# A change to a kernel

A Trainium2 kernel in Tile. Each change is traced through the code before it is run; then its result is given, and at the end why.

## The inputs

From the reference program:

~~~python
D_MODEL = 2048
BATCH = 1
SEQ = 512
DEPTH = 1
CTX_LEN = 256
GRID_W = 64
D_MIX = D_MODEL
D_FOURIER = D_MIX // 4
N_FGROUPS = 4
FG_DIM = D_FOURIER // N_FGROUPS
D_SSD = D_MIX - D_FOURIER
SSD_HEAD_DIM = 64
SSD_HEADS = D_SSD // SSD_HEAD_DIM
SSD_GROUPS = 4
HEADS_PER_GROUP = SSD_HEADS // SSD_GROUPS
D_STATE = 128
D_CONV = 5
CONV_DIM = D_SSD + 2 * SSD_GROUPS * D_STATE
CHUNK = 128
D_IN_PROJ = D_FOURIER + D_SSD + CONV_DIM + 2 * SSD_HEADS
D_FF = 4 * D_MODEL
EPS = 1e-6
kernel_name = 'hybrid_fnet_ssd_dit_trunk'
_drawn_inputs = setup_inputs
def setup_inputs(seed: int = 0) -> dict:
    key = jax.random.key(seed)
    ks = jax.random.split(key, 24)
    f32 = jnp.float32
    nrm = lambda k, shape, s: jax.random.normal(k, shape, f32) * s
    u_dt = jax.random.uniform(ks[12], (DEPTH, 2, SSD_HEADS), f32)
    dt0 = jnp.exp(u_dt * (np.log(0.1) - np.log(0.001)) + np.log(0.001)).astype(f32)
    dt_bias = dt0 + jnp.log(-jnp.expm1(-dt0))
    return {
        'x': nrm(ks[0], (BATCH, SEQ, D_MODEL), 1.0),
        'c': nrm(ks[1], (BATCH, D_MODEL), 1.0),
        'ctx': nrm(ks[2], (BATCH, CTX_LEN, D_MODEL), 1.0),
        'c_ctx': nrm(ks[3], (D_MODEL,), 1.0),
        'w_ada': nrm(ks[4], (DEPTH, D_MODEL, 6 * D_MODEL), 0.5 * D_MODEL ** -0.5),
        'b_ada': nrm(ks[5], (DEPTH, 6 * D_MODEL), 0.02),
        'g_mix': 1.0 + nrm(ks[6], (DEPTH, D_MODEL), 0.02),
        'w_in': nrm(ks[7], (DEPTH, D_MODEL, D_IN_PROJ), D_MODEL ** -0.5),
        'conv_w': nrm(ks[8], (DEPTH, D_CONV, CONV_DIM), D_CONV ** -0.5),
        'conv_b': nrm(ks[9], (DEPTH, CONV_DIM), 0.02),
        'dt_bias': dt_bias,
        'a_log': jnp.log(jax.random.uniform(ks[10], (DEPTH, 2, SSD_HEADS), f32, 1.0, 16.0)),
        'd_skip': 1.0 + nrm(ks[11], (DEPTH, SSD_HEADS), 0.1),
        'g_ssd_norm': 1.0 + nrm(ks[13], (DEPTH, D_SSD), 0.02),
        'w_fourier': nrm(ks[14], (DEPTH, N_FGROUPS, FG_DIM, FG_DIM), FG_DIM ** -0.5),
        'w_out': nrm(ks[15], (DEPTH, D_MIX, D_MODEL), D_MIX ** -0.5),
        'g_mlp': 1.0 + nrm(ks[16], (DEPTH, D_MODEL), 0.02),
        'w_mlp1': nrm(ks[17], (DEPTH, D_MODEL, D_FF), D_MODEL ** -0.5),
        'w_mlp2': nrm(ks[18], (DEPTH, D_FF, D_MODEL), D_FF ** -0.5),
        'g_final': 1.0 + nrm(ks[19], (D_MODEL,), 0.02),
    }
def setup_inputs(seed=0):
    import zlib
    import numpy as np
    out = dict(_drawn_inputs(seed))
    spreads = {}
    factors = {'ctx': 5.314,
     'c_ctx': 5.732,
     'g_mix': 7.429,
     'conv_b': 7.465,
     'd_skip': 35.752,
     'g_ssd_norm': 23.375,
     'g_mlp': 6.397,
     'g_final': 8.479}
    for name, (base, spread) in spreads.items():
        noise = np.random.default_rng([zlib.crc32(name.encode()), seed]).standard_normal(out[name].shape)
        drawn = base * np.exp(spread * noise) if base else spread * noise
        out[name] = __import__('jax').numpy.asarray(drawn.astype(out[name].dtype))
    for name, factor in factors.items():
        out[name] = (out[name] * factor).astype(out[name].dtype)
    return out
~~~

## The kernel

This version passes the check below.

~~~python
from contextlib import ExitStack
import concourse.bass as bass
import concourse.tile as tile
from concourse import mybir
from concourse._compat import with_exitstack
F32 = mybir.dt.float32
F32R = mybir.dt.float32r
AF = mybir.ActivationFunctionType
ALU = mybir.AluOpType
PSUM = bass.MemoryType.PSUM
DRAM = bass.MemoryType.DRAM
P = 128
D = 2048
KT = D // P
L = 512
LC = 256
NCH = L // P
NCC = LC // P
NG = 4
HG = 6
NH = NG * HG
FF = 8192
FC = 8
NFC = FF // P // FC
EPS = 1e-6
HALF = 1024
NL = L // 2 + 1
SLAB_IN = 944
NZ0 = 3
KNAT = 16
NSB = 15
BGS = 2
NBG = 4
NBZ = 8
SHARED = [(16 + k, 0) for k in range(2, 14)]
NZ1 = 9
N1S = 6
V_BADA = 0
V_GMIX = 96
V_GMLP = 112
V_GFIN = 128
V_GSSD = 144
V_DSK = 156
V_CW = 168
V_CB = 268
V_DTB = 288
V_N = 289
T_Z, T_X, T_B, T_C = 0, 12, 24, 28
@with_exitstack
def tile_hybrid_trunk(ctx, tc, xT, ctxT, cvec, ccol, vec, alog, w_ada, w_adr, w_ins, w_zs, w_in, w_dt, w_f, w_o, w_1s, w_1, w_2,
                      cst, sel_d, dft, cw_d, out):
    nc = tc.nc
    v = nc.vector
    s = nc.scalar
    te = nc.tensor
    const = ctx.enter_context(tc.tile_pool(name="const", bufs=1))
    big = ctx.enter_context(tc.tile_pool(name="big", bufs=16))
    dram = ctx.enter_context(tc.tile_pool(name="dram", bufs=1, space=DRAM))
    psa = ctx.enter_context(tc.tile_pool(name="psa", bufs=3, space=PSUM))
    psb = ctx.enter_context(tc.tile_pool(name="psb", bufs=5, space=PSUM))
    w_stack = ExitStack()
    pools = {}
    def open_weights(nraw, nsplit):
        pools["wp"] = w_stack.enter_context(tc.tile_pool(name="wp", bufs=nraw))
        pools["ws"] = w_stack.enter_context(tc.tile_pool(name="ws", bufs=nsplit))
    def acc(n=L):
        return psa.tile([P, L], F32, name="acc")[:, :n]
    def bank():
        return psb.tile([P, 512], F32, name="bank")
    def raw_tile():
        return pools["wp"].tile([P, HALF], F32, name="wraw")
    def load_split(src, n, b=None):
        with tc.high_priority():
            raw = raw_tile()[:, :n]
            hi = pools["ws"].tile([P, HALF], F32R, name="whi")[:, :n]
            lo = pools["ws"].tile([P, HALF], F32R, name="wlo")[:, :n]
            rv = raw if b is None else raw.rearrange("p (a b) -> p a b", b=b)
            nc.sync.dma_start(out=rv, in_=src)
            s.copy(hi, raw)
            v.tensor_sub(lo, raw, hi.bitcast(F32))
        if b is None:
            return hi, lo
        return hi.rearrange("p (a b) -> p a b", b=b), lo.rearrange("p (a b) -> p a b", b=b)
    def mm3(ps, a, b, first, last):
        te.matmul(ps, a[0], b[0], start=first, stop=False)
        te.matmul(ps, a[1], b[0], start=False, stop=False)
        te.matmul(ps, a[0], b[1], start=False, stop=last)
    def product(ps, src, x, cuts=(8, 16)):
        k0 = 0
        nk = len(x)
        for k1 in cuts:
            w = load_split(src[:, k0:k1], (k1 - k0) * src.shape[2], src.shape[2])
            for k in range(k0, k1):
                mm3(ps, (w[0][:, k - k0], w[1][:, k - k0]), x[k], k == 0, k == nk - 1)
            k0 = k1
    def big_pair():
        return big.tile([P, L], F32R, name="bh"), big.tile([P, L], F32R, name="bl")
    vt = const.tile([P, V_N], F32, name="vt")
    nc.sync.dma_start(out=vt, in_=vec)
    cstt = const.tile([P, 5, P], F32, name="cstt")
    ident, k_gt, k_lt, k_le, k_ge = (cstt[:, i] for i in range(5))
    ones = const.tile([P, P], F32, name="ones")
    v.memset(ones, 1.0)
    eps = const.tile([P, 1], F32, name="eps")
    v.memset(eps, EPS)
    mod = const.tile([P, 96], F32, name="mod")
    modc = const.tile([P, 32], F32, name="modc")
    part, partc = mod[:, 32:64], mod[:, 64:96]
    s1 = const.tile([P, KT], F32, name="s1")
    s1c = const.tile([P, KT], F32, name="s1c")
    s2 = const.tile([P, KT], F32, name="s2")
    cs = const.tile([P, KT], F32, name="cs")
    rstd_c = const.tile([P, LC], F32, name="rstd_c")
    def vcol(i):
        return vt[:, i:i + 1]
    def both_tables():
        return tc.keep_in_program_order(s.preload_act_table_set("natural_log_exp_and_others"))
    def issue_behind(ins, first):
        tc.add_manual_dep(ins.ins, first.ins.name,
                          mybir.DependencyInfo(mybir.DependencyClass.NoSync, mybir.DependencyReason.DATA),
                          reason="table set")
    def rstd_of(dst, ps, n, inv, pool, tags=("rs_m", "rs_t")):
        m = pool.tile([P, L], F32, name=tags[0])[:, :n]
        t = pool.tile([P, L], F32, name=tags[1])[:, :n]
        tables = both_tables()
        issue_behind(s.activation(t, ps, AF.Ln, bias=eps, scale=inv), tables)
        v.tensor_scalar(m, ps, inv, EPS, ALU.mult, ALU.add)
        s.activation(dst, t, AF.Exp, scale=-0.5)
        v.tensor_mul(t, dst, dst)
        v.scalar_tensor_tensor(t, m, -0.5, t, ALU.mult, ALU.mult)
        v.scalar_tensor_tensor(dst, t, 1.5, dst, ALU.add, ALU.mult)
    def modulate(hi, lo, src, rstd, scale, shift, tmp):
        v.scalar_tensor_tensor(tmp, src, scale, rstd, ALU.mult, ALU.mult)
        s.activation(hi, tmp, AF.Identity, bias=shift)
        v.scalar_tensor_tensor(lo, tmp, shift, hi.bitcast(F32), ALU.add, ALU.subtract)
    def ada_half(ch, hf, *sums):
        a = ara.tile([P, HALF], F32, name="araw")
        nc.sync.dma_start(out=a, in_=w_ada[ch, :, hf * HALF:(hf + 1) * HALF])
        for i, (dst, half, cond) in enumerate(sums):
            o = a if i == len(sums) - 1 else pools["ws"].tile([P, HALF], F32R, name="whi").bitcast(F32)
            first, last = vcol(V_BADA + ch), half[:, ch:ch + 1]
            v.tensor_tensor_reduce(o, a, cond[:, hf * HALF:(hf + 1) * HALF], 1.0, last if hf else first,
                                   ALU.mult, ALU.add, dst[:, ch:ch + 1] if hf else last)
    def spread(dst, i):
        for h in range(2):
            row = ara.tile([P, HALF], F32, name="araw")[:1]
            nc.sync.dma_start(out=row, in_=cvec[i:i + 1, h * HALF:(h + 1) * HALF])
            for j in range(2):
                ps = bank()
                te.matmul(ps, ones[:1], row[:, j * L:(j + 1) * L], start=True, stop=True)
                s.activation(dst[:, h * HALF + j * L:h * HALF + (j + 1) * L], ps, AF.Silu)
    def ada_rest(ci, pool, pool1):
        held = {}
        def step(k2):
            if k2 == 0:
                held["a"] = pool1.tile([P, 512], F32, name="adacc")
            a = held["a"]
            w = pool.tile([P, 2, 512], F32, name="araw")
            nc.sync.dma_start(out=w, in_=w_adr[ci - 8, k2])
            for j in range(2):
                k = 2 * k2 + j
                if k == 0:
                    v.tensor_scalar(a, w[:, j], cs[:, 0:1], None, ALU.mult)
                else:
                    v.scalar_tensor_tensor(a, w[:, j], cs[:, k:k + 1], a, ALU.mult, ALU.add)
            if k2 == 7:
                pt = bank()
                for j in range(4):
                    te.matmul(pt[:, 2 * j:2 * j + 2], a[:, j * P:(j + 1) * P], ones[:, 0:2], start=True, stop=True)
                sl = slice(ci * 4, ci * 4 + 4)
                v.tensor_add(mod[:, sl], pt[:, 0:8].rearrange("p (a b) -> p a b", b=2)[:, :, 0], vt[:, sl])
        return [lambda k2=k2: step(k2) for k2 in range(8)]
    smp_stack = ExitStack()
    smp = smp_stack.enter_context(tc.tile_pool(name="smp", bufs=1, side="right"))
    dt = smp.tile([P, 6, 2 * NH], F32, name="dt")
    dta = smp.tile([P, 6, 2 * NH], F32, name="dta")
    sdt = smp.tile([P, 6, 2 * NH], F32, name="sdt")
    dec = smp.tile([P, 6, 2 * NH], F32, name="dec")
    na = smp.tile([P, 2 * NH], F32, name="na")
    preh = smp.tile([56, L], F32R, name="preh")
    prel = smp.tile([56, L], F32R, name="prel")
    sel = smp.tile([56, 12, P], F32R, name="sel")
    open_weights(3, 2)
    ada_stack = ExitStack()
    ara1 = ada_stack.enter_context(tc.tile_pool(name="ara1", bufs=1))
    ara = ada_stack.enter_context(tc.tile_pool(name="ara", bufs=6))
    ccl = ara1.tile([P, 2 * HALF], F32, name="ccl")
    z_d = [dram.tile([P, L], F32, name=f"z{i}") for i in range(NZ1)]
    u_d = [dram.tile([P, L], F32, name=f"u{i}") for i in range(4)]
    y_d = [dram.tile([P, L], F32, name=f"y{i}") for i in range(13)]
    h_d = [[dram.tile([P, HG * 64], F32, name=f"h{d}{g}") for g in range(NG)] for d in range(2)]
    def dt_finish(ps, n, c0, pool, tags=("dtr", "dts")):
        r = pool.tile([48, L], F32, name=tags[0])[:, :n]
        s.activation(r, ps, AF.Identity, bias=vt[:48, V_DTB:V_DTB + 1])
        pt = bank()
        m = n // P
        w = m * 48
        for c in range(m):
            te.transpose(pt[:, c * 48:(c + 1) * 48], r[:, c * P:(c + 1) * P], ident[:48, :48])
        tmp = pool.tile([P, 4, NCH * 48], F32, name=tags[1])
        y, e, q, p = (tmp[:, i, :w] for i in range(4))
        v.tensor_copy(y, pt[:, :w])
        v.scalar_tensor_tensor(e, y, -1.0, y, ALU.mult, ALU.max)
        s.activation(e, e, AF.Exp, scale=-1.0)
        v.tensor_scalar(q, e, 2.0, None, ALU.add)
        v.reciprocal(q, q)
        v.tensor_mul(e, e, q)
        v.tensor_mul(q, e, e)
        v.tensor_scalar(p, q, 1.0 / 15, None, ALU.mult)
        for i in (13, 11, 9, 7, 5, 3):
            v.scalar_tensor_tensor(p, p, 1.0 / i, q, ALU.add, ALU.mult)
        v.scalar_tensor_tensor(p, p, 1.0, e, ALU.add, ALU.mult)
        v.tensor_scalar(y, y, 0.0, None, ALU.max)
        sl = slice(c0, c0 + m)
        def flat(t):
            return t[:, sl].rearrange("p a b -> p (a b)")
        v.scalar_tensor_tensor(flat(dt), p, 2.0, y, ALU.mult, ALU.add)
        v.tensor_mul(dta[:, sl], dt[:, sl], na.unsqueeze(1).broadcast_to([P, m, 48]))
        pd = bank()
        for c in range(m):
            te.matmul(pd[:, c * 48:c * 48 + 24], k_gt, dta[:, c0 + c, 0:24], start=True, stop=True)
            te.matmul(pd[:, c * 48 + 24:c * 48 + 48], k_lt, dta[:, c0 + c, 24:48], start=True, stop=True)
        s.activation(flat(sdt), pd[:, :w], AF.Exp)
        v.tensor_mul(sdt[:, sl], sdt[:, sl], dt[:, sl])
        pe = bank()
        te.matmul(pe[:, :w], ones, flat(dta), start=True, stop=True)
        s.activation(flat(dec), pe[:, :w], AF.Exp)
    todo = []
    def background(n):
        for _ in range(min(n, len(todo))):
            todo.pop(0)()
    def ctx_pair(i):
        def sums():
            ks = slice(2 * i, 2 * i + 2)
            v.scalar_tensor_tensor(s1c[:, ks], modc[:, 16 + 2 * i:18 + 2 * i], 1.0,
                                   vt[:, V_GMIX + 2 * i:V_GMIX + 2 * i + 2], ALU.add, ALU.mult)
        todo.extend([lambda ch=ch, hf=hf: ada_half(ch, hf, (modc, partc, ccl))
                     for ch in (16 + 2 * i, 17 + 2 * i, 2 * i, 2 * i + 1) for hf in range(2)
                     if (ch, hf) not in SHARED])
        todo.append(sums)
    for i in range(8):
        ctx_pair(i)
    xs_h = []
    with tc.tile_pool(name="st", bufs=1, side="right") as st, tc.tile_pool(name="st2", bufs=2, side="right") as st2, \
            tc.tile_pool(name="st4", bufs=3, side="right") as st4:
        cl = st.tile([P, 2 * HALF], F32, name="cl")
        xr = st.tile([P, KT, L], F32, name="xr")
        def ada_k(k):
            for ch in (16 + k, k):
                for hf in range(2):
                    if (ch, hf) in SHARED:
                        ada_half(ch, hf, (mod, part, cl), (modc, partc, ccl))
                    else:
                        ada_half(ch, hf, (mod, part, cl))
            v.scalar_tensor_tensor(s1[:, k:k + 1], mod[:, 16 + k:17 + k], 1.0, vcol(V_GMIX + k), ALU.add, ALU.mult)
        spread(cl, 0)
        nc.sync.dma_start(out=cs, in_=ccol)
        for h in range(8):
            sl = slice(h * 2, h * 2 + 2)
            nc.sync.dma_start(out=xr[:, sl], in_=xT[:, sl])
        s.activation(cs, cs, AF.Silu)
        qs = None
        for h in range(8):
            q = ara.tile([P, HALF], F32, name="araw")
            s.activation(q, xr[:, h * 2:h * 2 + 2].rearrange("p a b -> p (a b)"), AF.Square)
            if qs is not None:
                v.tensor_add(q, qs, q)
            qs = q
        ps = bank()
        for h in range(2):
            te.matmul(ps, ones, qs[:, h * L:(h + 1) * L], start=h == 0, stop=h == 1)
        rstd = st.tile([P, L], F32, name="rstd")
        rstd_of(rstd, ps, L, 1.0 / D, st2, ("sq", "sr"))
        spread(ccl, 1)
        ada_k(0)
        accs = [acc() for _ in range(3)] + [bank() for _ in range(5)]
        widths = [P, P, P, P, 48, P, P, P]
        for k in range(KT):
            if k < KNAT:
                w = raw_tile()[:, :SLAB_IN]
                nc.sync.dma_start(out=w, in_=w_ins[k])
            else:
                w = load_split(w_ins[k], SLAB_IN)
            if k == 1:
                nc.sync.dma_start(out=cstt, in_=cst)
                nc.sync.dma_start(out=na, in_=alog)
            hi, lo = big_pair()
            xs_h.append((hi, lo))
            tmp = st4.tile([P, L], F32, name="mtmp")
            v.tensor_mul(xr[:, k], xr[:, k], rstd)
            s.activation(tmp, xr[:, k], AF.Identity, bias=mod[:, k:k + 1], scale=s1[:, k:k + 1])
            s.copy(hi, tmp)
            o = 0
            for a, n in zip(accs, widths):
                if k < KNAT:
                    te.matmul(a[:n], w[:, o:o + n], tmp, start=k == 0, stop=k == KT - 1)
                else:
                    mm3(a[:n], (w[0][:, o:o + n], w[1][:, o:o + n]), (hi, lo), k == 0, k == KT - 1)
                o += n
            if k + 1 < KT:
                ada_k(k + 1)
            v.tensor_sub(lo, tmp, hi.bitcast(F32))
        xm = xs_h
        background(6)
        for i in range(4):
            u = st2.tile([P, L], F32, name="sr")
            v.tensor_copy(u, accs[i])
            nc.gpsimd.dma_start(out=u_d[i], in_=u)
        for i in range(NZ0):
            z = st2.tile([P, L], F32, name="sq")
            s.activation(z, accs[5 + i], AF.Silu)
            nc.gpsimd.dma_start(out=z_d[i], in_=z)
        s.activation(na, na, AF.Exp)
        v.tensor_scalar(na, na, -1.0, None, ALU.mult)
        dt_finish(accs[4][:48], L, 0, st)
        pp = bank()
        for c in range(NCH):
            te.matmul(pp[:24, c * P:(c + 1) * P], dta[:, c, 0:NH], k_le, start=True, stop=True)
            te.matmul(pp[32:56, c * P:(c + 1) * P], dta[:, c, NH:2 * NH], k_ge, start=True, stop=True)
        for b in (0, 32):
            s.copy(preh[b:b + 24], pp[b:b + 24, :])
            v.tensor_sub(prel[b:b + 24], pp[b:b + 24, :], preh[b:b + 24].bitcast(F32))
    gp_stack = ExitStack()
    gp1 = gp_stack.enter_context(tc.tile_pool(name="gp1", bufs=1, side="right"))
    gp2 = gp_stack.enter_context(tc.tile_pool(name="gp2", bufs=2, side="right"))
    zp_stack = ExitStack()
    zp = zp_stack.enter_context(tc.tile_pool(name="zp", bufs=2, side="right"))
    def ctx_stats():
        ps = bank()[:, :LC]
        for k4 in range(4):
            r = ara.tile([P, HALF], F32, name="araw").rearrange("p (a b) -> p a b", b=LC)
            nc.sync.dma_start(out=r, in_=ctxT[:, k4 * 4:k4 * 4 + 4])
            for j in range(4):
                k = k4 * 4 + j
                q = zp.tile([P, L], F32, name="zs")[:, :LC]
                s.activation(q, r[:, j], AF.Square)
                te.matmul(ps, ones, q, start=k == 0, stop=k == KT - 1)
        rstd_of(rstd_c, ps, LC, 1.0 / D, zp, ("zs", "zs"))
    def ctx_mod(i):
        r = ctp.tile([P, HALF], F32, name="cr").rearrange("p (a b) -> p a b", b=LC)
        nc.sync.dma_start(out=r, in_=ctxT[:, 4 * i:4 * i + 4])
        for j in range(4):
            k = 4 * i + j
            tmp = ctp.tile([P, LC], F32, name="ct")
            modulate(cmh[k], cml[k], r[:, j], rstd_c, s1c[:, k:k + 1], modc[:, k:k + 1], tmp)
    def z_tile(i, pool, name):
        ps = acc()
        product(ps, w_in[T_Z + i], xm)
        z = pool.tile([P, L], F32, name=name)
        s.activation(z, ps, AF.Silu)
        return z
    def z_spill(i):
        nc.gpsimd.dma_start(out=z_d[i], in_=z_tile(i, zp, "zs"))
    def fourier(g, fp, fp2, tb, cw, wf):
        u = fp2.tile([P, L], F32, name="fu")
        nc.gpsimd.dma_start(out=u, in_=u_d[g])
        pg = bank()
        for j in range(2):
            te.matmul(pg[:, j * P:(j + 1) * P], cw[:, j], wf[:, g], start=True, stop=True)
        gg = fp2.tile([P, 2 * P], F32, name="gg")
        s.copy(gg, pg[:, :2 * P])
        vv = fp2.tile([P, NCH, 2 * P], F32, name="vv")
        for c2 in range(2):
            pv = bank()
            for c in range(2):
                te.matmul(pv[:, c * 256:(c + 1) * 256], u[:, (c2 * 2 + c) * P:(c2 * 2 + c + 1) * P], gg,
                          start=True, stop=True)
            s.copy(vv[:, c2 * 2:c2 * 2 + 2], pv.rearrange("p (a b) -> p a b", b=256))
        pf = [bank()[:, :NL] for _ in range(2)]
        for j in range(2):
            for c in range(NCH):
                te.matmul(pf[j], vv[:, c, j * P:(j + 1) * P], tb[:, j * 4 + c], start=c == 0, stop=c == NCH - 1)
        a = fp2.tile([P, NL], F32, name="fa")
        s.copy(a, pf[0])
        f = fp2.tile([P, L], F32, name="ff")
        v.tensor_add(f[:, 0:NL], a, pf[1])
        v.tensor_sub(f[:, L - 1:NL - 1:-1], a[:, 1:L - NL + 1], pf[1][:, 1:L - NL + 1])
        nc.gpsimd.dma_start(out=y_d[g], in_=f)
    def conv(ps, t, row, o, raw):
        s.copy(raw, ps)
        ps = raw
        s.activation(o, ps, AF.Identity, bias=vcol(V_CB + t), scale=vcol(V_CW + t * 5 + 2))
        ar = o.rearrange("p (r c) -> p r c", c=row)
        pr = ps.rearrange("p (r c) -> p r c", c=row)
        for j in (0, 1, 3, 4):
            off = j - 2
            if off < 0:
                o_, i_ = ar[:, :, -off:], pr[:, :, :row + off]
            else:
                o_, i_ = ar[:, :, :row - off], pr[:, :, off:]
            v.scalar_tensor_tensor(o_, i_, vcol(V_CW + t * 5 + j), o_, ALU.mult, ALU.add)
        s.activation(o, o, AF.Silu)
    def to_tok(src, n, dst):
        pt = bank()
        for c in range(n // P):
            te.transpose(pt[:, c * P:(c + 1) * P], src[:, c * P:(c + 1) * P], ident)
        s.copy(dst, pt[:, :n].rearrange("p (c q) -> p c q", q=P))
    def lat_group(g, nbg, extra=None):
        def proj(t, o):
            ps = acc()
            product(ps, w_in[t], xm)
            conv(ps, t - T_X, 64, o, gp2.tile([P, L], F32, name="cvr"))
            background(nbg)
            return o
        bT = proj(T_B + g, gp1.tile([P, L], F32, name="bT"))
        b_tok = gp2.tile([P, NCH, P], F32, name="b_tok")
        to_tok(bT, L, b_tok)
        if extra:
            extra()
        x_tok = gp2.tile([P, NCH, HG * 64], F32, name="x_tok")
        xs_ = []
        for i in range(3):
            o = proj(T_X + g * 3 + i, gp2.tile([P, L], F32, name=f"xT{i}"))
            to_tok(o, L, x_tok[:, :, i * P:(i + 1) * P])
            xs_.append(o)
        cT = proj(T_C + g, gp2.tile([P, L], F32, name="cT"))
        return bT, b_tok, cT, xs_, x_tok
    with tc.tile_pool(name="fp", bufs=1, side="right") as fp, tc.tile_pool(name="fp2", bufs=1, side="right") as fp2:
        tb = fp.tile([P, 8, NL], F32, name="tb")
        cw = fp.tile([P, 2, P], F32, name="cw")
        wf = fp.tile([P, 4, P], F32, name="wf")
        nc.gpsimd.dma_start(out=cw, in_=cw_d)
        nc.gpsimd.dma_start(out=wf, in_=w_f)
        nc.gpsimd.dma_start(out=tb, in_=dft)
        nxt = lat_group(0, NBG, ctx_stats)
        for h in range(2):
            selr = raw_tile()[:56, :6 * P].rearrange("p (a b) -> p a b", b=P)
            nc.sync.dma_start(out=selr, in_=sel_d[:, h * 6:h * 6 + 6])
            s.copy(sel[:, h * 6:h * 6 + 6], selr)
        for g in range(4):
            fourier(g, fp, fp2, tb, cw, wf)
            z_spill(NZ0 + g)
            background(NBZ)
    background(len(todo))
    ada_stack.close()
    cm_stack = ExitStack()
    cmp_ = cm_stack.enter_context(tc.tile_pool(name="cmp", bufs=1))
    cmh = [cmp_.tile([P, LC], F32R, name=f"cmh{k}") for k in range(KT)]
    cml = [cmp_.tile([P, LC], F32R, name=f"cml{k}") for k in range(KT)]
    cm = list(zip(cmh, cml))
    ctp = zp_stack.enter_context(tc.tile_pool(name="ctp", bufs=3, side="right"))
    for i in range(4):
        if NZ0 + 4 + i < NZ1:
            z_spill(NZ0 + 4 + i)
        ctx_mod(i)
    zp_stack.close()
    cp_stack = ExitStack()
    cp = cp_stack.enter_context(tc.tile_pool(name="cp", bufs=1, side="right"))
    cp2 = cp_stack.enter_context(tc.tile_pool(name="cp2", bufs=2, side="right"))
    bgp = cp_stack.enter_context(tc.tile_pool(name="bgp", bufs=2, side="right"))
    bgp1 = cp_stack.enter_context(tc.tile_pool(name="bgp1", bufs=1, side="right"))
    for ci in range(8, 12):
        todo.extend(ada_rest(ci, bgp, bgp1))
    ps = acc(LC)[:48]
    product(ps, w_dt, cm)
    dt_finish(ps, LC, NCH, cp, ("cxs", "cx_tok"))
    for g in range(NG):
        b_tok = cp.tile([P, NCC, P], F32, name="cb_tok")
        x_tok = cp.tile([P, NCC, HG * 64], F32, name="cx_tok")
        for i in range(4):
            t = T_B + g if i == 0 else T_X + g * 3 + i - 1
            ps = acc(LC)
            product(ps, w_in[t], cm)
            o = cp2.tile([P, 2 * LC], F32, name="cva")
            conv(ps, t - T_X, LC, o[:, :LC], o[:, LC:])
            to_tok(o[:, :LC], LC, b_tok if i == 0 else x_tok[:, :, (i - 1) * P:i * P])
            background(2)
        for d in range(2):
            hsl = slice(d * NH + g * HG, d * NH + (g + 1) * HG)
            xs = cp.tile([P, NCC, HG, 64], F32, name="cxs")
            v.tensor_mul(xs, x_tok.rearrange("p c (h q) -> p c h q", q=64),
                         sdt[:, NCH:, hsl].unsqueeze(3).broadcast_to([P, NCC, HG, 64]))
            c0, c1 = (0, 1) if d == 0 else (1, 0)
            st_ps = [bank()[:, :HG * 64] for _ in range(2)]
            for c in (c0, c1):
                te.matmul(st_ps[c], b_tok[:, c], xs[:, c].rearrange("p h q -> p (h q)"), start=True, stop=True)
            h = cp.tile([P, HG, 64], F32, name="ch")
            v.tensor_mul(h, st_ps[c0].rearrange("p (h q) -> p h q", q=64),
                         dec[:, NCH + c1, hsl].unsqueeze(2).broadcast_to([P, HG, 64]))
            hf_ = h.rearrange("p h q -> p (h q)")
            v.tensor_add(hf_, hf_, st_ps[c1])
            nc.gpsimd.dma_start(out=h_d[d][g], in_=hf_)
    background(len(todo))
    cp_stack.close()
    cm_stack.close()
    sp_stack = ExitStack()
    sp = sp_stack.enter_context(tc.tile_pool(name="sp", bufs=1, side="right"))
    sp2 = sp_stack.enter_context(tc.tile_pool(name="sp2", bufs=2, side="right"))
    sbg = sp_stack.enter_context(tc.tile_pool(name="sbg", bufs=2, side="right"))
    sbg1 = sp_stack.enter_context(tc.tile_pool(name="sbg1", bufs=1, side="right"))
    for ci in range(12, NSB):
        todo.extend(ada_rest(ci, sbg, sbg1))
    def gate(i, u, z, qa):
        v.tensor_mul(u, u, z)
        if i == 0:
            s.activation(qa, u, AF.Square)
        else:
            q = sp2.tile([P, L], F32, name="ee")
            s.activation(q, u, AF.Square)
            v.tensor_add(qa, qa, q)
    def z_last():
        accs = [acc() for _ in range(3)]
        for k2 in range(8):
            w = load_split(w_zs[k2], 768, 384)
            for j in range(2):
                k = 2 * k2 + j
                for i in range(3):
                    sl = slice(i * P, (i + 1) * P)
                    mm3(accs[i], (w[0][:, j, sl], w[1][:, j, sl]), xm[k], k == 0, k == KT - 1)
        return accs
    def scan_group(g, bT, b_tok, cT, xT_, x_tok):
        pc = bank()
        for c in range(NCH):
            sl = slice(c * P, (c + 1) * P)
            te.matmul(pc[:, sl], bT[:, sl], cT[:, sl], start=True, stop=True)
        cbu = sp.tile([P, NCH, P], F32, name="cbu")
        cbl = sp.tile([P, NCH, P], F32, name="cbl")
        pcv = pc.rearrange("p (c q) -> p c q", q=P)
        v.tensor_mul(cbu, pcv, k_le.unsqueeze(1).broadcast_to([P, NCH, P]))
        v.tensor_mul(cbl, pcv, k_ge.unsqueeze(1).broadcast_to([P, NCH, P]))
        hg = sp.tile([P, 2, HG * 64], F32, name="hg")
        for d in range(2):
            nc.gpsimd.dma_start(out=hg[:, d], in_=h_d[d][g])
        qa = sp.tile([P, L], F32, name="qa")
        for i in range(3):
            h0 = g * HG + 2 * i
            hsl = [slice(d * NH + h0, d * NH + h0 + 2) for d in range(2)]
            xt = x_tok[:, :, i * P:(i + 1) * P].rearrange("p c (h q) -> p c h q", q=64)
            hs, xd = [], []
            for d in range(2):
                xs = sp.tile([P, NCH, 2, 64], F32, name="xs")
                v.tensor_mul(xs, xt, sdt[:, :NCH, hsl[d]].unsqueeze(3).broadcast_to([P, NCH, 2, 64]))
                pst = bank()
                order = list(range(NCH)) if d == 0 else list(range(NCH - 1, -1, -1))
                for c in order[:-1]:
                    te.matmul(pst[:, c * P:(c + 1) * P], b_tok[:, c], xs[:, c].rearrange("p h q -> p (h q)"),
                              start=True, stop=True)
                ht = sp.tile([P, NCH, P], F32, name=f"hs{d}")
                prev = hg[:, d, i * P:(i + 1) * P]
                lst = [None] * NCH
                lst[order[0]] = prev
                for c, cn in zip(order[:-1], order[1:]):
                    for hh in range(2):
                        q = slice(hh * 64, hh * 64 + 64)
                        v.scalar_tensor_tensor(ht[:, cn, q], prev[:, q], dec[:, c, hsl[d].start + hh:hsl[d].start + hh + 1],
                                               pst[:, c * P + hh * 64:c * P + hh * 64 + 64], ALU.mult, ALU.add)
                    prev = ht[:, cn]
                    lst[cn] = prev
                hs.append(lst)
                x_d = sp.tile([P, NCH, 2, 64], F32, name=f"xd{d}")
                v.tensor_mul(x_d, xt, dt[:, :NCH, hsl[d]].unsqueeze(3).broadcast_to([P, NCH, 2, 64]))
                xd.append(x_d)
            py = bank()
            for hf in range(2):
                cs = slice(2 * hf, 2 * hf + 2)
                rr = []
                for d in range(2):
                    if True:
                        r = sp2.tile([P, 2, 2, P], F32, name=f"r{d}")
                        v.tensor_mul(r, dta[:, cs, hsl[d]].unsqueeze(3).broadcast_to([P, 2, 2, P]),
                                     (k_le if d == 0 else k_ge).unsqueeze(1).unsqueeze(1).broadcast_to([P, 2, 2, P]))
                        rr.append(r.rearrange("p a b c -> p (a b c)"))
                sg = bank()
                for n in range(2):
                    te.matmul(sg, cstt[:, 1 + n], rr[n], start=n == 0, stop=n == 1)
                e = sp.tile([P, 2, 2, P], F32, name="e")
                s.activation(e.rearrange("p a b c -> p (a b c)"), sg, AF.Exp)
                ms = []
                for d in range(2):
                    m = sp.tile([P, 2, 2, P], F32, name=f"m{d}")
                    v.tensor_mul(m, e, (cbu if d == 0 else cbl)[:, cs].unsqueeze(2).broadcast_to([P, 2, 2, P]))
                    ms.append(m)
                for cc in range(2):
                    c = 2 * hf + cc
                    for hh in range(2):
                        for d in range(2):
                            te.matmul(py[hh * 64:hh * 64 + 64, c * P:(c + 1) * P], xd[d][:, c, hh], ms[d][:, cc, hh],
                                      start=c == 0 and d == 0, stop=c == NCH - 1 and d == 1)
            u = xT_[i]
            v.scalar_tensor_tensor(u, u, vcol(V_DSK + g * 3 + i), py, ALU.mult, ALU.add)
            for d in range(2):
                pb = bank()
                b = 32 * d
                te.matmul(pb, sel[b:b + 24, g * 3 + i], preh[b:b + 24], start=True, stop=False)
                te.matmul(pb, sel[b:b + 24, g * 3 + i], prel[b:b + 24], start=False, stop=True)
                ee = sp2.tile([P, L], F32, name="ee")
                s.activation(ee, pb, AF.Exp)
                po = bank()
                for c in range(NCH):
                    sl = slice(c * P, (c + 1) * P)
                    te.matmul(po[:, sl], hs[d][c], cT[:, sl], start=True, stop=True)
                v.tensor_mul(ee, po, ee)
                v.tensor_add(u, u, ee)
            if g < NG - 1:
                z = sp2.tile([P, L], F32, name="zt")
                nc.gpsimd.dma_start(out=z, in_=z_d[g * 3 + i])
                gate(i, u, z, qa)
            background(BGS)
        if g == NG - 1:
            background(len(todo))
            accs = z_last()
            between()
            for i in range(3):
                z = sp2.tile([P, L], F32, name="zt")
                s.activation(z, accs[i], AF.Silu)
                gate(i, xT_[i], z, qa)
        pn = bank()
        te.matmul(pn, ones, qa, start=True, stop=True)
        r = sp.tile([P, L], F32, name="xd0")
        rstd_of(r, pn, L, 1.0 / (HG * 64), sp2, ("ee", "zt"))
        for i in range(3):
            v.scalar_tensor_tensor(xT_[i], xT_[i], vcol(V_GSSD + g * 3 + i), r, ALU.mult, ALU.mult)
            if g < NG - 1:
                nc.gpsimd.dma_start(out=y_d[4 + g * 3 + i], in_=xT_[i])
        return xT_
    def cat_split(src):
        hi, lo = big_pair()
        s.copy(hi, src)
        v.tensor_sub(lo, src, hi.bitcast(F32))
        return hi, lo
    cat = []
    def between():
        for k in range(13):
            r = gp2.tile([P, L], F32, name="cvr")
            nc.gpsimd.dma_start(out=r, in_=y_d[k])
            cat.append(cat_split(r))
    for g in range(NG):
        cur = nxt
        ys = scan_group(g, *cur)
        if g + 1 < NG:
            nxt = lat_group(g + 1, 0)
    background(len(todo))
    for i in range(3):
        cat.append(cat_split(ys[i]))
    first = []
    for j in range(3):
        ps = acc()
        first.append(ps)
        k0 = 0
        for k1 in (8, 13):
            w = load_split(w_o[j][:, k0:k1], (k1 - k0) * P, P)
            for k in range(k0, k1):
                mm3(ps, (w[0][:, k - k0], w[1][:, k - k0]), cat[k], k == 0, False)
            k0 = k1
    sp_stack.close()
    gp_stack.close()
    smp_stack.close()
    xp = ctx.enter_context(tc.tile_pool(name="xp", bufs=1, side="right"))
    xp2 = ctx.enter_context(tc.tile_pool(name="xp2", bufs=2, side="right"))
    x2 = [xp.tile([P, L], F32, name=f"x2_{j}") for j in range(KT)]
    a1 = xp.tile([P, L], F32, name="nacc")
    g2_stack = ExitStack()
    g2p = g2_stack.enter_context(tc.tile_pool(name="g2", bufs=3, side="right"))
    for ci in range(NSB, 24):
        todo.extend(ada_rest(ci, g2p, g2p))
    def sumsq(accum, k):
        if k == 0:
            s.activation(accum, x2[k], AF.Square)
        else:
            q = xp2.tile([P, L], F32, name="nq")
            s.activation(q, x2[k], AF.Square)
            v.tensor_add(accum, accum, q)
    for j in range(KT):
        nc.sync.dma_start(out=x2[j], in_=xT[:, j])
        if j < 3:
            ps = first[j]
            w = load_split(w_o[j][:, 13:16], 3 * P, P)
            for k in range(13, KT):
                mm3(ps, (w[0][:, k - 13], w[1][:, k - 13]), cat[k], False, k == KT - 1)
        else:
            ps = acc()
            product(ps, w_o[j], cat)
        v.scalar_tensor_tensor(x2[j], ps, mod[:, 32 + j:33 + j], x2[j], ALU.mult, ALU.add)
        sumsq(a1, j)
        background((21 - NSB) // 2)
    v.scalar_tensor_tensor(s2, mod[:, 64:80], 1.0, vt[:, V_GMLP:V_GMLP + KT], ALU.add, ALU.mult)
    def norm(accum):
        ps = bank()
        te.matmul(ps, ones, accum, start=True, stop=True)
        r = xp.tile([P, L], F32, name="nr")
        rstd_of(r, ps, L, 1.0 / D, xp2, ("nq", "nt"))
        return r
    r = norm(a1)
    x3 = []
    accs = [acc() for _ in range(3)] + [bank() for _ in range(N1S - 3)]
    for k in range(KT):
        hi, lo = big_pair()
        x3.append((hi, lo))
        tmp = xp2.tile([P, L], F32, name="nq")
        modulate(hi, lo, x2[k], r, s2[:, k:k + 1], mod[:, 48 + k:49 + k], tmp)
        w = load_split(w_1s[k], N1S * P)
        for i in range(N1S):
            mm3(accs[i], (w[0][:, i * P:(i + 1) * P], w[1][:, i * P:(i + 1) * P]), (hi, lo), k == 0, k == KT - 1)
    hp_stack = ExitStack()
    hp = hp_stack.enter_context(tc.tile_pool(name="hp", bufs=10, side="right"))
    def hidden(ps):
        rl = xp2.tile([P, L], F32, name="rl")
        s.activation(rl, ps, AF.Relu)
        v.tensor_mul(rl, rl, rl)
        hi = hp.tile([P, L], F32R, name="hh")
        lo = hp.tile([P, L], F32R, name="hl")
        s.copy(hi, rl)
        v.tensor_sub(lo, rl, hi.bitcast(F32))
        return hi, lo
    a2 = a1
    for fc in range(NFC):
        hh = []
        for i in range(FC):
            t = fc * FC + i
            if t < N1S:
                ps = accs[t]
            else:
                ps = acc()
                product(ps, w_1[t - N1S], x3)
            hh.append(hidden(ps))
            background(4)
        for j in range(KT):
            ps = acc()
            w = load_split(w_2[fc, j], FC * P, P)
            for k in range(FC):
                mm3(ps, (w[0][:, k], w[1][:, k]), hh[k], k == 0, k == FC - 1)
            v.scalar_tensor_tensor(x2[j], ps, mod[:, 80 + j:81 + j], x2[j], ALU.mult, ALU.add)
            if fc == NFC - 1:
                sumsq(a2, j)
    r = norm(a2)
    for k in range(KT):
        v.scalar_tensor_tensor(x2[k], x2[k], vcol(V_GFIN + k), r, ALU.mult, ALU.mult)
        (nc.sync if k % 2 else nc.scalar).dma_start(out=out[k * P:(k + 1) * P], in_=x2[k])
    hp_stack.close()
    g2_stack.close()
    w_stack.close()
def _loaded(nc, dst, src):
    nc.sync.dma_start(out=dst, in_=src)
    return dst
def kernel(**inputs):
    import numpy as np
    import concourse.bacc as _bacc
    from concourse.bass_utils import run_bass_kernel_spmd as _run
    g = {k: np.asarray(a) for k, a in inputs.items()}
    f = np.float32
    def cols(a):
        return np.ascontiguousarray(a.reshape(-1, P).T)
    def ptile(a, n):
        k = a.shape[0] // P
        return np.ascontiguousarray(a.reshape(k, P, a.shape[1] // n, n).transpose(2, 1, 0, 3))
    xT = np.ascontiguousarray(g['x'][0].T.reshape(KT, P, L).transpose(1, 0, 2))
    ctxT = np.ascontiguousarray(g['ctx'][0].T.reshape(KT, P, LC).transpose(1, 0, 2))
    cvec = np.stack([g['c'][0], g['c_ctx']])
    cw = np.ascontiguousarray(g['conv_w'][0].T.reshape(20, P, 5).transpose(1, 0, 2).reshape(P, 100))
    dtb = np.zeros((P, 1), f)
    dtb[:48, 0] = g['dt_bias'][0].reshape(48)
    vec = np.concatenate([cols(g['b_ada'][0]), cols(g['g_mix'][0]), cols(g['g_mlp'][0]), cols(g['g_final']),
                          cols(g['g_ssd_norm'][0]), cols(np.repeat(g['d_skip'][0], 64)), cw, cols(g['conv_b'][0]),
                          dtb], 1)
    alog = np.ascontiguousarray(np.broadcast_to(g['a_log'][0].reshape(1, 48), (P, 48)))
    ccol = np.ascontiguousarray(g['c'][0].reshape(KT, P).T)
    w_ada = np.ascontiguousarray(g['w_ada'][0][:, :2 * D].T).reshape(32, P, D)
    w_adr = np.ascontiguousarray(g['w_ada'][0][:, 2 * D:].reshape(8, 2, P, 16, 512).transpose(3, 0, 2, 1, 4))
    wi = g['w_in'][0]
    w_ins = np.ascontiguousarray(np.concatenate([wi[:, 0:512], wi[:, 4608:4656], wi[:, 512:512 + NZ0 * P]], 1)).reshape(
        KT, P, SLAB_IN)
    w_zs = np.ascontiguousarray(wi[:, 512 + NZ1 * P:512 + 12 * P].reshape(8, 2, P, 384).transpose(0, 2, 1, 3))
    w_in = ptile(wi[:, 512:4608], P)
    w_dt = ptile(wi[:, 4608:], 48)[0]
    w_f = np.ascontiguousarray(g['w_fourier'][0].transpose(1, 0, 2))
    w_o = ptile(g['w_out'][0], P)
    w_1s = np.ascontiguousarray(g['w_mlp1'][0][:, :N1S * P]).reshape(KT, P, N1S * P)
    w_1 = ptile(g['w_mlp1'][0][:, N1S * P:], P)
    w_2 = np.ascontiguousarray(g['w_mlp2'][0].reshape(NFC, FC, P, KT, P).transpose(0, 3, 2, 1, 4))
    i = np.arange(P)
    k_, s_ = i[:, None], i[None, :]
    cst = np.ascontiguousarray(np.stack([k_ == s_, k_ > s_, k_ < s_, k_ <= s_, k_ >= s_], 1).astype(f))
    sel_d = np.zeros((56, 12, P), f)
    for j in range(12):
        for q in range(P):
            sel_d[j * 2 + q // 64, j, q] = 1.0
            sel_d[32 + j * 2 + q // 64, j, q] = 1.0
    t = np.arange(L)
    ang = 2 * np.pi * ((t[:, None] * t[None, :NL]) % L) / L
    dft = np.concatenate([np.cos(ang).reshape(4, P, NL), np.sin(ang).reshape(4, P, NL)]).transpose(1, 0, 2)
    dft = np.ascontiguousarray(dft.astype(f))
    ang = 2 * np.pi * ((k_ * s_) % P) / P
    cw_d = np.ascontiguousarray(np.stack([np.cos(ang) / 256.0, -np.sin(ang) / 256.0], 1).astype(f))
    loc = locals()
    names = ["xT", "ctxT", "cvec", "ccol", "vec", "alog", "w_ada", "w_adr", "w_ins", "w_zs", "w_in", "w_dt", "w_f", "w_o", "w_1s", "w_1", "w_2",
             "cst", "sel_d", "dft", "cw_d"]
    nc = _bacc.Bacc("TRN2", target_bir_lowering=False, num_devices=1)
    arrays, args = {}, []
    for n in names:
        a = loc[n]
        arrays[f"in_{n}_dram"] = a
        args.append(nc.dram_tensor(f"in_{n}_dram", a.shape, mybir.dt.from_np(a.dtype), kind="ExternalInput").ap())
    args.append(nc.dram_tensor("out_0_dram", (D, L), F32, kind="ExternalOutput").ap())
    with tile.TileContext(nc) as tc:
        tile_hybrid_trunk(tc, *args)
    r = _run(nc, [arrays], core_ids=[0])
    o = r.results[0]["out_0_dram"]
    return np.ascontiguousarray(o.T).reshape(1, L, D)
~~~

## The check

Each version is built for the chip and then run in the instruction-level simulator with its race detector on. The run must end, and the outputs must be finite and agree with the reference within bounds. A version can fail by a data race, a semaphore race, a deadlock, NaN or inf, wrong values, a read of memory that it has not written, or a refusal by the build. The simulator fills memory that was never written with NaN and refuses most reads of bytes that still belong to an earlier tile. Tile gives a tile its slot at its first write; tiles of one tag take their slots in the order in which the code first writes them, while other ready work may be reordered; a deadlock over slots is found when the kernel is built.

## Change 1, to the kernel above

~~~diff
--- before.py
+++ after.py
@@ -107,8 +107,8 @@
     modc = const.tile([P, 32], F32, name="modc")
     part, partc = mod[:, 32:64], mod[:, 64:96]
     s1 = const.tile([P, KT], F32, name="s1")
-    s1c = const.tile([P, KT], F32, name="s1c")
-    s2 = const.tile([P, KT], F32, name="s2")
+    s1c = s1
+    s2 = s1
     cs = const.tile([P, KT], F32, name="cs")
     rstd_c = const.tile([P, LC], F32, name="rstd_c")
     def vcol(i):
@@ -177,9 +177,10 @@
     sdt = smp.tile([P, 6, 2 * NH], F32, name="sdt")
     dec = smp.tile([P, 6, 2 * NH], F32, name="dec")
     na = smp.tile([P, 2 * NH], F32, name="na")
-    preh = smp.tile([56, L], F32R, name="preh")
-    prel = smp.tile([56, L], F32R, name="prel")
-    sel = smp.tile([56, 12, P], F32R, name="sel")
+    pre = smp.tile([56, 2, L], F32R, name="pre")
+    pch = smp.tile([112, 2, 2, P], F32R, name="pch")
+    sel = smp.tile([112, 72], F32R, name="sel")
+    selp = smp.tile([56, 12, P], F32R, name="selp")
     open_weights(3, 2)
     ada_stack = ExitStack()
     ara1 = ada_stack.enter_context(tc.tile_pool(name="ara1", bufs=1))
@@ -313,13 +314,33 @@
         s.activation(na, na, AF.Exp)
         v.tensor_scalar(na, na, -1.0, None, ALU.mult)
         dt_finish(accs[4][:48], L, 0, st)
-        pp = bank()
-        for c in range(NCH):
-            te.matmul(pp[:24, c * P:(c + 1) * P], dta[:, c, 0:NH], k_le, start=True, stop=True)
-            te.matmul(pp[32:56, c * P:(c + 1) * P], dta[:, c, NH:2 * NH], k_ge, start=True, stop=True)
-        for b in (0, 32):
-            s.copy(preh[b:b + 24], pp[b:b + 24, :])
-            v.tensor_sub(prel[b:b + 24], pp[b:b + 24, :], preh[b:b + 24].bitcast(F32))
+        scr = ara.tile([P, HALF], F32, name="araw")
+        v.memset(scr[:, :896], 0.0)
+        lp = scr[:, 0:448].rearrange("p (d c h) -> p d c h", d=2, c=NCH)
+        lc = scr[:, 448:896].rearrange("p (d f h) -> p d f h", d=2, f=2)
+        for d in range(2):
+            mask = k_le if d == 0 else k_ge
+            for o in (0, 32):
+                v.tensor_copy(lp[:, d, :, o:o + NH], dta[:, :NCH, d * NH:(d + 1) * NH])
+            for f in range(2):
+                for o in (0, 64):
+                    v.tensor_copy(lc[:, d, f, o:o + 48].rearrange("p (c h) -> p c h", c=NCH),
+                                  dta[:, :NCH, d * NH + f * 12:d * NH + f * 12 + 12])
+            pp = bank()
+            for c in range(NCH):
+                te.matmul(pp[:56, c * P:(c + 1) * P], lp[:, d, c], mask, start=True, stop=True)
+            hi = pools["ws"].tile([P, HALF], F32R, name="whi")[:, :L]
+            s.copy(pre[0:32, d], pp[0:32, :])
+            s.copy(hi[32:56], pp[32:56, :])
+            v.tensor_sub(pre[32:56, d], pp[32:56, :], hi[32:56].bitcast(F32))
+            pg = bank()[:, :2 * P]
+            for f in range(2):
+                te.matmul(pg[:112, f * P:(f + 1) * P], lc[:, d, f], mask, start=True, stop=True)
+            hi = pools["ws"].tile([P, HALF], F32R, name="whi")[:, :2 * P]
+            po = pch[:, d].rearrange("p f s -> p (f s)")
+            s.copy(po[0:64], pg[0:64])
+            s.copy(hi[64:112], pg[64:112])
+            v.tensor_sub(po[64:112], pg[64:112], hi[64:112].bitcast(F32))
     gp_stack = ExitStack()
     gp1 = gp_stack.enter_context(tc.tile_pool(name="gp1", bufs=1, side="right"))
     gp2 = gp_stack.enter_context(tc.tile_pool(name="gp2", bufs=2, side="right"))
@@ -372,7 +393,7 @@
                 te.matmul(pf[j], vv[:, c, j * P:(j + 1) * P], tb[:, j * 4 + c], start=c == 0, stop=c == NCH - 1)
         a = fp2.tile([P, NL], F32, name="fa")
         s.copy(a, pf[0])
-        f = fp2.tile([P, L], F32, name="ff")
+        f = gp2.tile([P, L], F32, name="cvr")
         v.tensor_add(f[:, 0:NL], a, pf[1])
         v.tensor_sub(f[:, L - 1:NL - 1:-1], a[:, 1:L - NL + 1], pf[1][:, 1:L - NL + 1])
         nc.gpsimd.dma_start(out=y_d[g], in_=f)
@@ -423,10 +444,10 @@
         nc.gpsimd.dma_start(out=wf, in_=w_f)
         nc.gpsimd.dma_start(out=tb, in_=dft)
         nxt = lat_group(0, NBG, ctx_stats)
-        for h in range(2):
-            selr = raw_tile()[:56, :6 * P].rearrange("p (a b) -> p a b", b=P)
-            nc.sync.dma_start(out=selr, in_=sel_d[:, h * 6:h * 6 + 6])
-            s.copy(sel[:, h * 6:h * 6 + 6], selr)
+        selr = raw_tile()[:112, :72]
+        nc.sync.dma_start(out=selr, in_=sel_d)
+        s.copy(sel, selr)
+        s.copy(selp.rearrange("p j (h q) -> p (j h) q", q=64), selr[:56, :NH].unsqueeze(2).broadcast_to([56, NH, 64]))
         for g in range(4):
             fourier(g, fp, fp2, tb, cw, wf)
             z_spill(NZ0 + g)
@@ -551,38 +572,29 @@
                 v.tensor_mul(x_d, xt, dt[:, :NCH, hsl[d]].unsqueeze(3).broadcast_to([P, NCH, 2, 64]))
                 xd.append(x_d)
             py = bank()
-            for hf in range(2):
-                cs = slice(2 * hf, 2 * hf + 2)
-                rr = []
-                for d in range(2):
-                    if True:
-                        r = sp2.tile([P, 2, 2, P], F32, name=f"r{d}")
-                        v.tensor_mul(r, dta[:, cs, hsl[d]].unsqueeze(3).broadcast_to([P, 2, 2, P]),
-                                     (k_le if d == 0 else k_ge).unsqueeze(1).unsqueeze(1).broadcast_to([P, 2, 2, P]))
-                        rr.append(r.rearrange("p a b c -> p (a b c)"))
-                sg = bank()
-                for n in range(2):
-                    te.matmul(sg, cstt[:, 1 + n], rr[n], start=n == 0, stop=n == 1)
-                e = sp.tile([P, 2, 2, P], F32, name="e")
-                s.activation(e.rearrange("p a b c -> p (a b c)"), sg, AF.Exp)
+            for hh in range(2):
+                h = h0 + hh
                 ms = []
                 for d in range(2):
-                    m = sp.tile([P, 2, 2, P], F32, name=f"m{d}")
-                    v.tensor_mul(m, e, (cbu if d == 0 else cbl)[:, cs].unsqueeze(2).broadcast_to([P, 2, 2, P]))
+                    sg = bank()
+                    te.matmul(sg, sel[:56, h:h + 1].broadcast_to([56, P]), pre[:, d], start=True, stop=False)
+                    j = 24 + (h % 12) * NCH
+                    te.matmul(sg, pch[:, d, h // 12], sel[:, j:j + NCH].unsqueeze(2).broadcast_to([112, NCH, P]),
+                              start=False, stop=True)
+                    e = sp.tile([P, NCH, P], F32, name=f"e{d}")
+                    s.activation(e.rearrange("p a b -> p (a b)"), sg, AF.Exp)
+                    m = sp.tile([P, NCH, P], F32, name=f"m{d}")
+                    v.scalar_tensor_tensor(m, e, 1.0, cbu if d == 0 else cbl, ALU.min, ALU.mult)
                     ms.append(m)
-                for cc in range(2):
-                    c = 2 * hf + cc
-                    for hh in range(2):
-                        for d in range(2):
-                            te.matmul(py[hh * 64:hh * 64 + 64, c * P:(c + 1) * P], xd[d][:, c, hh], ms[d][:, cc, hh],
-                                      start=c == 0 and d == 0, stop=c == NCH - 1 and d == 1)
+                for c in range(NCH):
+                    for d in range(2):
+                        te.matmul(py[hh * 64:hh * 64 + 64, c * P:(c + 1) * P], xd[d][:, c, hh], ms[d][:, c],
+                                  start=c == 0 and d == 0, stop=c == NCH - 1 and d == 1)
             u = xT_[i]
             v.scalar_tensor_tensor(u, u, vcol(V_DSK + g * 3 + i), py, ALU.mult, ALU.add)
             for d in range(2):
                 pb = bank()
-                b = 32 * d
-                te.matmul(pb, sel[b:b + 24, g * 3 + i], preh[b:b + 24], start=True, stop=False)
-                te.matmul(pb, sel[b:b + 24, g * 3 + i], prel[b:b + 24], start=False, stop=True)
+                te.matmul(pb, selp[:, g * 3 + i], pre[:, d], start=True, stop=True)
                 ee = sp2.tile([P, L], F32, name="ee")
                 s.activation(ee, pb, AF.Exp)
                 po = bank()
@@ -770,11 +782,12 @@
     i = np.arange(P)
     k_, s_ = i[:, None], i[None, :]
     cst = np.ascontiguousarray(np.stack([k_ == s_, k_ > s_, k_ < s_, k_ <= s_, k_ >= s_], 1).astype(f))
-    sel_d = np.zeros((56, 12, P), f)
-    for j in range(12):
-        for q in range(P):
-            sel_d[j * 2 + q // 64, j, q] = 1.0
-            sel_d[32 + j * 2 + q // 64, j, q] = 1.0
+    sel_d = np.zeros((112, 72), f)
+    for h in range(NH):
+        sel_d[[h, 32 + h], h] = 1.0
+    for h in range(12):
+        for c in range(NCH):
+            sel_d[[c * 12 + h, 64 + c * 12 + h], 24 + h * NCH + c] = -1.0
     t = np.arange(L)
     ang = 2 * np.pi * ((t[:, None] * t[None, :NL]) % L) / L
     dft = np.concatenate([np.cos(ang).reshape(4, P, NL), np.sin(ang).reshape(4, P, NL)]).transpose(1, 0, 2)
~~~

### Trace

1. The diff, hunk by hunk.
 - `s1c = s1`, `s2 = s1`: two const tiles of 64 bytes become aliases.
 - smp: `preh`, `prel`, old `sel` go; `pre [56,2,512]`, `pch [112,2,2,128]`, `sel [112,72]`, `selp [56,12,128]`, all F32R, come.
 - After `dt_finish`: an `araw` scratch, two `bank()` tiles and two `whi` tiles per direction.
 - Fourier: `ff` moves to gp2's `cvr` tag.
 - One `selr` DMA, then copies to `sel` and `selp`.
 - `scan_group`: decay comes from differences of cumulative sums; `r0`, `r1`, `e` go, `e0`, `e1` come; `py` loops reordered.
 - Host: `sel_d` becomes [112,72].

2. Does the alias lose a live value? `s1` columns are written in `ada_k(k)` and read by `s.activation(tmp, xr[:, k], ... scale=s1[:, k:k + 1])`. The `s1c` writes sit in `todo`, first run by `background(6)` after the k loop. All finish at `background(len(todo))` before `ctx_mod` reads them. `s2` is written after the `w_o` loop, after the last `ctx_mod`. Lifetimes are disjoint in program order, and Tile adds the write-after-read waits on the shared tile.

3. Space, in bytes per partition with 32-byte padding; the limit is about 208 KiB.
 - const: 1184+2560+512+32+384+128+64+64+1024 = 5952. big: 16·2·2048 = 65536. wp 12288, ws 16384, ara1 8192, ara 24576. Sum 132928.
 - smp: 4608+192+4096+2048+288+6144 = 17376. Sum 150304.
 - st phase: st 8192+32768+2048+2048+3072 = 48128, st2 8192, st4 6144. Total 212768, about 60 spare.
 - Fourier phase: gp1 2048, gp2 2·18432 = 36864, zp 4096, fp 8224+1024+2048 = 11296, fp2 without `ff` 2048+1024+4096+1056 = 8224. Total 212832, next to nothing spare.
 - ctx phase: 100160+17376+32768+38912 = 189216, plus 23040 for cp, cp2, bgp, bgp1 = 212256.
 The sums fit by a little; a small unseen reservation is the only way this turns into a refusal.

4. The scratch: is every byte read also written? `lp` covers 0:448 = 2·4·56 and `lc` 448:896 = 2·2·112. The memset covers 896 columns. For d=0, `lp[:, 0, :, 0:24]` and `32:56` get `dta[:, :4, 0:24]`, leaving 24:32 zero. For `lc`, 0:48 and 64:112 get (c, h) with 12 heads, leaving 48:64 zero. So `pp[:56]` is fully written across four 128-column pieces, and `pg[:112]` across two.

5. `start=True` on each column piece: does a later one damage an earlier one? The Trainium skill's PSUM page says the flag clears bits, not data, and nothing accumulates over the earlier pieces. Closed.

6. Splits into `pre` and `pch`. `pre[0:32]` gets hi (rows 24:32 zero), `pre[32:56]` gets lo from `hi[32:56]`, rows written one line before. `po[0:64]` and `po[64:112]` follow the same scheme. Start partitions are 0, 32 and 64, with 24 rows from 32 and 48 from 64. Each subtraction has one PSUM and one SBUF tensor, starting in the same quadrant. All 56 and 112 rows exist before any matmul.

7. Can the slots jam? `scr` is one `araw` among six, released after the last `pg` matmul. The `whi` tiles, four in all over two slots, are each dead after their subtraction. `wlo` is not taken, so no pair is half-held. Closed.

8. Selector indices. `sel_d[[h, 32 + h], h]` adds hi and lo of head h. For h=0: j=24, rows c·12 and 64+c·12, columns 24..27. For h=13: h%12=1, j=28, `pch[:, d, 1]`. For h=23: j=68, columns 68:72, rows up to 64+47 = 111. The host writes column `24 + h*NCH + c` at rows c·12+h, matching `lc`. `selp` flattens (j h) with stride 64 and takes column 2j+h, as the old `sel` did.

9. Is the exponent the same? d=0: cum(l) − cum(s) with `k_le` is the sum over s<k≤l, which the old `k_gt`/`k_le` product gave. d=1: with `k_ge`, it is the sum over l≤k<s, the old second term. Output rows are s, columns (c, l), which agrees with `cbu`.

10. The masked half: for l<s, d=0, the difference is positive. `g_mix` is scaled by 7.429, so dt can be several units and a reaches 16; sums of thousands occur and Exp gives +inf in `e0`. Does it become NaN? `v.scalar_tensor_tensor(m, e, 1.0, cbu..., ALU.min, ALU.mult)` makes it 1.0 first and then multiplies by a zero of `cbu`. The exponent itself is finite minus finite. The inf stays in scratch `e`; the printed check speaks of outputs being finite. It remains a small doubt.

11. Cancellation: with sums near 3000, an fp32 ulp is about 2.4e-4, and the hi/lo split keeps about that much. A decay near 1 may carry an error of some 1e-4 to 1e-3. The old code summed only the interval. The bounds are not printed; the terms so affected belong to fast-decaying heads, so a failure is possible but not shown.

12. Operands. `sel[:56, h:h + 1].broadcast_to([56, P])` is a zero-step stationary, and the moving `sel[:, j:j + NCH].unsqueeze(2)...` has 4·128 = 512 columns with a zero inner step into a 2-D `sg`. Partition dims are 56 and 112 from 0, and both operands are F32R written as F32R. The Trainium skill does not say that a zero step is barred; the access pattern is a step/count pair, so it is expressible. Some doubt remains about F32R rules.

13. `py` order: hh outer, c inner, start only at c=0, d=0. That clears bits for 64 partitions, two whole quadrants; c=1, d=0 overwrites on clear bits and d=1 adds. The other hh lies in other quadrants. Sound.

14. Banks: `sg` is drained by Exp, `py` follows it, five slots. `e0`, `m0` are single-buffered, but each reuse waits only on earlier matmuls. `cvr` for `f` is read by one DMA and then freed. The removed `cs` slice in `scan_group` has no remaining reader there, and the new local `h` is read only in its loop.

15. Weighing: no certain fault. The riskiest new access is the `e` tile holding inf, closed by the `ALU.min` line before the multiply. Behind it rank the tight space, the zero-step F32R operands, and the cancellation. A pass is forecast.

Verdict before the run: it passes the check (chance of passing: 68 in 100).

### Result

The version produced NaN or inf.

~~~text
NonfiniteError: dt.float32@bank_3694_set:[[512, 128], [1, 512]]_acted has 26888 nonfinite elements, 41.02783203125%
~~~

## Trying a fix

Step 10 found this overflow but wrongly let it through. The message's 128 by 512 "bank" access fits `sg`; 26888 of 65536 elements, 41.03%, fit the masked half. `ALU.min` after `AF.Exp` comes too late; the exponent needs its cap of zero before it.

~~~diff
--- before.py
+++ after.py
@@ -583,7 +583,9 @@
                               start=False, stop=True)
                     e = sp.tile([P, NCH, P], F32, name=f"e{d}")
-                    s.activation(e.rearrange("p a b -> p (a b)"), sg, AF.Exp)
+                    ef = e.rearrange("p a b -> p (a b)")
+                    v.tensor_scalar(ef, sg, 0.0, None, ALU.min)
+                    s.activation(ef, ef, AF.Exp)
                     m = sp.tile([P, NCH, P], F32, name=f"m{d}")
-                    v.scalar_tensor_tensor(m, e, 1.0, cbu if d == 0 else cbl, ALU.min, ALU.mult)
+                    v.tensor_mul(m, e, cbu if d == 0 else cbl)
                     ms.append(m)
                 for c in range(NCH):
~~~

Every exponent is at most zero, so `AF.Exp` stays within 0 and 1. Kept entries are sums of nonpositive `dta`, so the cap changes only rounding residue there; the rest meets zeros of `cbu` or `cbl`. No tile or bank is added, and `sg` is now drained by the Vector engine. The cancellation of large cumulative sums, which the first failure may have hidden, remains the main risk and is probably within bounds. Chance of passing: 86 in 100.

The patched version passed the check.

The run confirms that clamping before `AF.Exp` removes the failure, and that the differences of cumulative sums meet the bounds; the patched version was not run on a chip. The patch cures the fault, since no infinity is formed. It keeps the whole change except the fused minimum, and costs one more Vector instruction per head and direction, for which `Exp` must wait.

## Why change 1 failed

The deciding rule comes from the message: a nonfinite activation result fails, even in scratch. In the passing kernel the product of `k_gt`/`k_lt` with masked `r` summed only negative terms or none, so Exp never exceeded 1.

By the code a chip would not be harmed: `sg` is finite, min gives 1.0, and `cbu` or `cbl` is zero there. No chip run was made.

The trace in hindsight. Step 10 reached the spot and then wrongly reduced it to "a small doubt". The clamp on which it relied protects `m`, not `e`. It also leaned on "the printed check speaks of outputs being finite", although the same check lists "NaN or inf" as a failure of its own. Step 15 repeated the error by naming `ALU.min` as the line that closes the risk. The order of the two instructions was enough to show it: `s.activation` writes `e` before `v.scalar_tensor_tensor` reads it.

Step 11's cancellation is still in the patched version, which keeps the same differences and met the bounds, so it is not a failure under this check. Step 14 erred in a detail that did not matter here: a reuse of `e0` waits on the Vector instruction that reads it, not on a matmul. The space sums of step 3 recount correctly.

To carry over. When a masked decay is rebuilt as Exp of a difference of cumulative sums, check the sign of the exponent on the masked side, and clamp before Exp. A minimum applied afterwards leaves inf in the tile that Exp wrote, and this checker rejects that.
